# A change to a kernel

A Trainium2 kernel in raw Bass. Each change is traced through the code before it is run; then its result is given, and at the end why.

## The inputs

From the reference program:

~~~python
D_MODEL = 1024
BATCH = 1
SEQ = 256
DEPTH = 1
GRID_W = 64
CTX_LEN = 256
RMS_EPS = 1e-6
SHORT_CONV = 3
D_HYENA = 512
HYENA_ORDER = 2
HYENA_EMB_BANDS = 16
HYENA_EMB_DIM = 1 + 2 * HYENA_EMB_BANDS
HYENA_FILTER_HIDDEN = 64
HYENA_DECAY_TARGET = 1e-2
HYENA_MIN_DECAY = math.log(HYENA_DECAY_TARGET) / 1.5
HYENA_MAX_DECAY = math.log(HYENA_DECAY_TARGET) / 0.3
MLSTM_HEADS = 4
MLSTM_HEAD_DIM = 128
D_MLSTM = MLSTM_HEADS * MLSTM_HEAD_DIM
MLSTM_CHUNK = 128
N_BRANCHES = 2
HY_COLS = (HYENA_ORDER + 1) * D_HYENA
ML_COLS = 4 * D_MLSTM
GATE_COLS = 4 * MLSTM_HEADS
MERGE_COLS = N_BRANCHES * D_MODEL
ML_START = HY_COLS
GATE_START = ML_START + ML_COLS
MERGE_START = GATE_START + GATE_COLS
D_IN_PROJ = MERGE_START + MERGE_COLS
N_EXPERTS = 16
EC_CAPACITY_FACTOR = 2
D_FF_EXPERT = 2 * D_MODEL
DEPTH_2 = 2
N_HEADS = 8
N_KV_HEADS = 2
HEAD_DIM = 64
GQA_GROUP = N_HEADS // N_KV_HEADS
ATTN_WIDTH = N_HEADS * HEAD_DIM
KV_WIDTH = N_KV_HEADS * HEAD_DIM
WINDOW = 128
def setup_inputs(seed=0):
    out = dict(first_inputs(seed))
    for name, value in second_inputs(seed + 1).items():
        if name != "x":
            out[name + "_2"] = value
    return out
def setup_inputs(seed=0):
    import zlib
    import numpy as np
    out = dict(_drawn_inputs(seed))
    spreads = {}
    factors = {'b_ada': 2.824,
     'norm_mix_g': 7.892,
     'norm_ffn_g': 39.789,
     'hy_f_b1': 8.0,
     'hy_f_b2': 6.321,
     'ml_norm_g': 200.0,
     'b_gate_2': 8.0,
     'attn_sink_2': 27.794,
     'ctx': 8.0,
     'c_ctx': 8.0,
     'b_in': 4.137,
     'ml_conv': 8.0}
    for name, (base, spread) in spreads.items():
        noise = np.random.default_rng([zlib.crc32(name.encode()), seed]).standard_normal(out[name].shape)
        drawn = base * np.exp(spread * noise) if base else spread * noise
        out[name] = __import__('jax').numpy.asarray(drawn.astype(out[name].dtype))
    for name, factor in factors.items():
        out[name] = (out[name] * factor).astype(out[name].dtype)
    return out
~~~

## The kernel

This version passes the check below. Parts that the changes do not touch are left out, as marked.

~~~python
from contextlib import ExitStack
import numpy as np
import concourse.bass as bass
from concourse import mybir
from concourse.alu_op_type import AluOpType as ALU
F32 = mybir.dt.float32
F32R = mybir.dt.float32r
U32 = mybir.dt.uint32
ACT = mybir.ActivationFunctionType
X = mybir.AxisListType.X
P = 128
D = 1024
KD = D // P
T = 256
# ... lines 15 to 25 left out
FT = 22
# ... lines 27 to 35 left out
LAYER_SLOTS = 88
# ... lines 37 to 45 left out
LAYERS_AT = FIRST_SLOTS + NE * EXPERT_SLOTS
# ... lines 47 to 50 left out
for _i in range(1, FT // 2):
    FFN_SLOTS += [("up", 2 * _i), ("up", 2 * _i + 1), ("down", _i - 1)]
FFN_SLOTS.append(("down", FT // 2 - 1))
# ... lines 54 to 56 left out
DOWN_STEPS = FT // 2
# ... lines 58 to 92 left out
def build(nc, d):
    with ExitStack() as ctx:
        def sb(name, shape, dt=F32):
            return ctx.enter_context(nc.sbuf_tensor(name, shape, dt))
        signals = {}
        def sig(name):
            if name not in signals:
                signals[name] = ctx.enter_context(nc.semaphore(name))
            return signals[name]
        with nc.sbuf_tensor("ring_lo", [P, RING, SLOT], F32R) as ring_lo:
            pass
        ring = sb("ring", [P, RING, SLOT])
        cols = sb("cols", [P, N_COLS])
        lcols = sb("lcols", [P, N_LCOLS])
        const = sb("const", [P, 2 * P + T])
        ident, ones, iota = const[:, 0:P], const[:, P:2 * P], const[:, 2 * P:]
        x_tok = sb("x_tok", [P, TT, D])
        area_n = sb("area_n", [P, 4096])
        area_h = sb("area_h", [P, 4096])
        ada_rows = sb("ada_rows", [P, 3, 512])
        ada_cols = sb("ada_cols", [P, 2, 48])
        mod1 = sb("mod1", [P, 2, KD])
        mod2 = sb("mod2", [P, KD])
        stat = sb("stat", [P, 3, 4])
        silu_c = sb("silu_c", [P, KD, 32])
        wgate = sb("wgate", [P, KD, 16])
        vbias = sb("vbias", [P, HYC])
        wrouter = sb("wrouter", [P, KD, NE])
        topi = sb("topi", [P, NE * 2], U32)
        fin_rows = sb("fin_rows", [P, D])
# ... lines 123 to 128 left out
            k_area = early("k_area", H * 2 * T)
            q_area = early("q_area", H * T)
            tail = early("tail", EXTRA - N_TABS - 4 * TT * HYC - 8 * T - 3 * H * T)
        with nc.sbuf_tensor("ring_b", [P, RING, SLOT], F32) as ring_b:
            pass
# ... lines 134 to 141 stand in the diff
        hid_lo = sb("hid_lo", [P, 4, T], F32R)
        with nc.sbuf_tensor("att_r", [P, 4096], F32R) as att_r:
            pass
        att_area = sb("att_area", [P, 4096])
        with nc.sbuf_tensor("scan_area", [P, 4368], F32) as scan_area:
            pass
        tabs2 = sb("tabs2", [P, N_TABS2])
        with nc.sbuf_tensor("expert_area", [P, 2560], F32) as expert_area:
            pass
        mixer_area = sb("mixer_area", [P, 2560])
        ps = ctx.enter_context(nc.psum_tensor("ps", [P, 8, 512], F32))
        def bank(i):
            return ps[:, i, :]
# ... lines 155 to 239 left out
        sa2 = r.take(2, T)
        hid = r.take(2, T)
# ... lines 242 to 256 left out
        mT = (u_hi, u_lo)
# ... lines 258 to 266 left out
        def _(sp):
            sp.wait_ge(sig("filt_loaded"), 16)
            def load(pair, n):
                half = (ring, ring_b)[pair // PAIRS]
                s = pair % PAIRS * 2
                sp.dma_start(half[:, s:s + 2, :].rearrange("p s n -> p (s n)"),
                             d["stream"][n]).then_inc(sig(f"pair_loaded{pair}"), 16)
# ... lines 274 to 296 left out
        @block.scalar
        def _(act):
            A = nc.scalar
            act.dma_start(cols[:, :], d["cols"]).then_inc(sig("cols_loaded"), 16)
            act.dma_start(filt, d["filt"]).then_inc(sig("filt_loaded"), 16)
# ... lines 302 to 310 stand in the diff
                    A.activation(stat[:, 2, 0:1], col("eps"), ACT.Sqrt)
                for t in range(TT):
                    if source is not None:
                        act.wait_ge(source, before + t + 1)
                    step(A.activation(scratch, src[:, t, :], ACT.Square, accum_out=stat[:, at, t:t + 1]))
# ... lines 316 to 319 left out
            A.activation(silu_c[:, :, 0:2], cols[:, 0:16].rearrange("p (k s) -> p k s", s=2),
                         ACT.Silu).then_inc(sig("silu_ready"), 1)
# ... lines 322 to 370 left out
            for h in range(H):
                act.wait_ge(sig("conv_done"), h + 1)
                A.activation(kT[:, h, :], kT[:, h, :], ACT.Silu).then_inc(sig("k_ready"), 1)
            for h in range(H):
                act.wait_ge(sig("conv_done"), 4 + h + 1)
                A.activation(qT[:, h, :], qT[:, h, :], ACT.Silu).then_inc(sig("q_ready"), 1)
# ... lines 377 to 428 left out
            with act.Fori(0, NE) as e:
                act.wait_ge(sig("a_ps"), e + 1)
                A.activation(sa, bank(4), ACT.Silu).then_inc(sig("sa_ready"), 1)
                act.wait_ge(sig("ye_ps"), e + 1)
                A.copy(ye, ps[:, 6:8, :].rearrange("p b n -> p (b n)")).then_inc(sig("ye_ready"), 1)
            def upper(l, n):
                turn = l * (LAYER_SLOTS // RING) + (LAYER_TURNS + n // RING)
                act.wait_ge(sig(f"pair_loaded{n % RING // 2}"), turn * 16 + 16)
                base = l * LAYER_SLOTS + LAYERS_AT
                if n == ALONE[2]:
                    act.wait_ge(sig("slot_used"), base + MIX_AT + 17)
                elif n == ALONE[1]:
                    act.wait_ge(sig("slot_used"), base + ALONE[0] + 1)
                elif l == 0 and n in (0, 1, 2, 3):
                    act.wait_ge(sig("slot_used"), LAYERS_AT - RING)
                elif n == ALONE[0]:
                    act.wait_ge(sig("slot_used"), base - LAYER_SLOTS + ALONE[2] + 1)
                elif PLACE[n] >= SPLITS:
                    act.wait_ge(sig("slot_used"), base + IN_TURN[PLACE[n] - SPLITS] + 1)
                else:
                    act.wait_ge(sig("slot_used"), base - LAYER_SLOTS + IN_TURN[PLACE[n] - SPLITS] + 1)
                A.copy(upper_part(n), ring[:, n % RING, :]).then_inc(
                    sig("alone_hi_ready") if n in ALONE else sig("w_hi_ready"), 1)
            def upper_next(l, n):
# ... lines 453 to 455 left out
                elif l + 1 < LAYERS:
# ... lines 457 to 460 left out
            for l in range(LAYERS):
# ... lines 462 to 469 left out
                def upper_turned(n, t):
                    for b in range(2):
                        act.wait_ge(sig("uT_ps"), (l * 3 + n) * 4 + t * 2 + b + 1)
                        A.copy(u_hi[:, 4 * b:4 * b + 4, t * P:(t + 1) * P],
# ... lines 474 to 492 left out
                    else:
                        upper_next(*before[1])
                def ffn(f, before):
                    begin(2 * f, before)
# ... lines 497 to 507 stand in the diff
                                       bank(0).rearrange("p (i t) -> p i t", i=2)).then_inc(sig("hidT_hi"), 1)
                        if n == 1:
                            upper_next(l, at)
                        elif n >= 2:
# ... lines 512 to 514 left out
                        elif n == 28 and l + 1 < LAYERS:
# ... lines 516 to 591 left out
        def _(dve):
# ... lines 593 to 601 left out
            def sine_argument(n, bias):
                dve.wait_ge(sig("filter_ps"), n + 1)
                a, k = arg[0:HID, :], turns[0:HID, :]
                step(V.tensor_scalar(a, bank(n)[0:HID, 0:T], bias, None, ALU.add))
                step(V.tensor_scalar(k, a, 1 / (2 * np.pi), 12582912.0, ALU.mult, ALU.add))
                step(V.tensor_scalar(k, k, 12582912.0, None, ALU.subtract))
                step(V.scalar_tensor_tensor(a, k, -6.28125, a, ALU.mult, ALU.add))
                step(V.scalar_tensor_tensor(a, k, -(2 * np.pi - 6.28125), a, ALU.mult, ALU.add))
# ... lines 610 to 615 left out
            for o in range(ORDERS):
                dve.wait_ge(sig("filter_ps"), 3 + o)
                for t in range(TT):
                    b0, b1 = bank((2 + 4 * o + t) % 8), bank((4 + 4 * o + t) % 8)
                    V.tensor_tensor(pm_tmp[:, 0, :], b0, decay[:, t, :], ALU.mult)
                    step(V.scalar_tensor_tensor(pm_tmp[:, 1, :], b1, col("not_first", t), decay[:, t, :],
                                                ALU.mult, ALU.mult))
                    V.tensor_tensor(pm[o][:, 0, t, :], pm_tmp[:, 0, :], pm_tmp[:, 1, :], ALU.add)
# ... lines 624 to 635 left out
            def ada_row(r, b):
                dve.wait_ge(sig("ada_ps"), r + 1)
                V.tensor_tensor(ada_rows[:, r, :], bank(b), ada_rows[:, r, :], ALU.add).then_inc(sig("ada_row"), 1)
            def ada_col(r, b):
                dve.wait_ge(sig("ada_T_ps"), r + 1)
                v = bank(b).rearrange("p (q g s) -> p q g s", q=4, g=4)
                for s in range(2):
# ... lines 643 to 649 stand in the diff
            for s in range(2):
                last = V.scalar_tensor_tensor(mod1[:, s, :], ada_cols[:, s, 8:16], 1.0, col("g_mix", 0, 8),
                                              ALU.add, ALU.mult)
            last.then_inc(sig("mod1_ready"), 1)
            dve.wait_ge(sig("mod1_ready"), 1)
            for k in range(1, KD, 2):
                dve.wait_ge(sig("hT_ps"), k + 1)
                for s in range(2):
                    last = V.tensor_scalar(hT[:, k, s * T:(s + 1) * T], ps[:, k, s * T:(s + 1) * T],
                                           mod1[:, s, k:k + 1], ada_cols[:, s, k:k + 1], ALU.mult, ALU.add)
                last.then_inc(sig("hT_ready"), 1)
            dve.wait_ge(sig("unit_kept"), 1)
            V.tensor_tensor(gates[0:H], gates[0:H], cols[0:H, COLS["b_gate"]:COLS["b_gate"] + 4].unsqueeze(2)
                            .broadcast_to([H, 4, 2 * T]), ALU.add).then_inc(sig("gates_biased"), 1)
            def short_conv(c, dst, taps, parts):
# ... lines 665 to 668 left out
                for start, n, w in parts:
                    ui = u[:, start:start + n * w].rearrange("p (n w) -> p n w", w=w)
                    yi = dst[:, start:start + n * w].rearrange("p (n w) -> p n w", w=w)
                    step(V.scalar_tensor_tensor(yi[:, :, 1:], ui[:, :, 0:w - 1], taps[:, 0:1], yi[:, :, 1:],
                                                ALU.mult, ALU.add))
                    last = V.scalar_tensor_tensor(yi[:, :, 0:w - 1], ui[:, :, 1:], taps[:, 2:3],
                                                  yi[:, :, 0:w - 1], ALU.mult, ALU.add)
# ... lines 676 to 687 left out
            for s in range(2):
                for part in range(2):
                    last = V.tensor_tensor_scan(along(bcum, s, part), along(g_forget, s, part), zrow[0:H, :], 0.0,
                                                ALU.add, ALU.add)
            step(last)
            step(V.tensor_tensor(g_in[0:H], g_in[0:H], bcum[0:H], ALU.subtract))
            step(V.tensor_reduce(mcols[0:H, 0:2], g_in[0:H, :, T:], X, ALU.max))
            step(V.tensor_scalar(mcols[0:H, 2:4], mcols[0:H, 0:2], 0.0, None, ALU.max))
            for s in range(2):
                end = 2 * T - 1 if s == 0 else T
                last = V.tensor_tensor(mcols[0:H, 4 + s:5 + s], mcols[0:H, 2 + s:3 + s],
                                       bcum[0:H, s, end:end + 1], ALU.add)
# ... lines 700 to 705 left out
            for s in range(2):
                V.tensor_scalar(lnb[0:H, s, 0:T], mrow[0:H, s, :], mcols[0:H, 4 + s:5 + s], None, ALU.subtract)
                last = V.tensor_tensor(lnb[0:H, s, T:], mrow[0:H, s, :], bcum[0:H, s, 0:T], ALU.add)
# ... lines 709 to 712 left out
            for t in range(2 * TT):
                dve.wait_ge(sig("v_ps"), t + 1)
                V.tensor_tensor(v_tok[:, t, :, 0:P], bank(4 + t).rearrange("p (h e) -> p h e", h=H),
                                vbias[:, :].rearrange("p (h e) -> p h e", h=H), ALU.add).then_inc(sig("v_kept"), 1)
# ... lines 717 to 732 left out
            for h in range(H):
# ... lines 734 to 750 left out
                elif h == 2:
                    ada_row(2, 2)
                elif h == 3:
# ... lines 754 to 756 left out
                for t in range(TT):
                    step(V.tensor_tensor(inter[:, t, :], bank(6 + t)[:, 0:2 * VW], inter[:, t, :], ALU.add))
# ... lines 759 to 762 left out
                for t in range(TT):
                    step(V.tensor_scalar(hm[:, t, h, :], inter[:, t, 0:P], den[:, t, 0:1], None, ALU.mult))
                    last = V.scalar_tensor_tensor(hm[:, t, h, :], inter[:, t, VW:VW + P], den[:, t, 1:2],
                                                  hm[:, t, h, :], ALU.mult, ALU.add)
# ... lines 767 to 770 left out
            V.tensor_reduce(hstat, hsq, X, ALU.add).then_inc(sig("hsum_ready"), 1)
# ... lines 772 to 801 left out
            for k in range(KD):
# ... lines 803 to 805 left out
                V.tensor_tensor(merge[:, k, 0, :], merge[:, k, 0, :], merge[:, k, 1, :],
                                ALU.add).then_inc(sig("merged"), 1)
# ... lines 808 to 810 left out
            for t in range(TT):
                dve.wait_ge(sig("mixed1_ps"), t + 1)
                step(V.tensor_tensor(gtmp[:, t, :], two_banks(4 + 2 * t), grow, ALU.mult))
                V.tensor_tensor(x_tok[:, t, :], x_tok[:, t, :], gtmp[:, t, :], ALU.add).then_inc(sig("x1_ready"), 1)
            dve.wait_ge(sig("ada_cols_ready"), 3)
            step(V.scalar_tensor_tensor(mod2[:, :], ada_cols[:, 0, 32:40], 1.0, col("g_ffn", 0, 8),
                                        ALU.add, ALU.mult))
            normalize(step, sig("rms_ready"), 2 * TT, 0, x_tok, xn, sig("norm_ready"))
            for k in (2, 3, 6, 7):
                if k % 2 == 0:
                    dve.wait_ge(sig("h2T_ps"), k // 2 + 1)
                V.tensor_scalar(h2T[:, k, :], bank(k // 2)[:, (k % 2) * T:(k % 2 + 1) * T], mod2[:, k:k + 1],
                                ada_cols[:, 0, 24 + k:25 + k], ALU.mult, ALU.add).then_inc(sig("h2T_ready_v"), 1)
            dve.wait_ge(sig("logits_ps"), 1)
            lg = ps[:, 4:8:2, 0:NE]
            step(V.tensor_reduce(esum, lg, X, ALU.max))
# ... lines 827 to 829 left out
            step(V.tensor_reduce(esum, aff, X, ALU.add))
# ... lines 831 to 851 left out
            with dve.Fori(0, NE) as e:
# ... lines 853 to 857 left out
                V.tensor_tensor(xe, xe, ada_cols[:, 0, 24:32].unsqueeze(2).broadcast_to([P, KD, CAP]),
                                ALU.add).then_inc(sig("xe_ready"), 1)
# ... lines 860 to 873 left out
            def lower_next(l, n):
# ... lines 875 to 877 left out
                elif l + 1 < LAYERS:
# ... lines 879 to 883 left out
            for t in range(TT):
                step(V.tensor_tensor(gtmp2[:, t, :], two_banks(2 * t), grow2, ALU.mult))
                V.tensor_tensor(x_tok[:, t, :], x_tok[:, t, :], gtmp2[:, t, :], ALU.add).then_inc(sig("x2_ready"), 1)
# ... lines 887 to 894 left out
            for l in range(LAYERS):
# ... lines 896 to 902 left out
                def lower_turned(n, t, b):
                    dve.wait_ge(sig("u_hi_ready"), (l * 3 + n) * 4 + t * 2 + b + 1)
                    u = slice(4 * b, 4 * b + 4), slice(t * P, (t + 1) * P)
                    V.tensor_tensor(u_lo[:, u[0], u[1]], bank(2 * t + b).rearrange("p (k q) -> p k q", k=4),
                                    u_hi[:, u[0], u[1]].bitcast(F32), ALU.subtract).then_inc(sig("u_ready"), 1)
                def add_ffn(done, t):
                    dve.wait_ge(sig("down_step"), done * DOWN_STEPS - 1 + t)
                    V.scalar_tensor_tensor(x_tok[:, t, :], two_banks(2 * t), 0.5, x_tok[:, t, :],
                                           ALU.mult, ALU.add).then_inc(sig("h_ready"), 1)
                def add_mixer(done, t):
                    dve.wait_ge(sig("mixer_ps"), (done - 1) * TT + t + 1)
                    V.tensor_tensor(x_tok[:, t, :], two_banks(2 * t), x_tok[:, t, :],
                                    ALU.add).then_inc(sig("h_ready"), 1)
                def begin(n, add, done):
                    if add is None:
# ... lines 918 to 921 left out
                    else:
                        add(done, 0)
                        norm(n, 0)
                        lower_turned(n, 0, 0)
                        add(done, 1)
# ... lines 927 to 930 left out
                def ffn(f, add, done, before):
                    begin(2 * f, add, done)
                    if before is None:
                        lower(0, 2)
                    else:
                        lower_next(*before[0])
                    at, base = FFN_AT[f], (l * 2 + f) * FT
                    for n, (kind, i) in enumerate(FFN_SLOTS[0:-2]):
                        if kind == "up":
                            if i == 2:
                                dve.wait_ge(sig("hidT_hi"), l * 2 + f + 1)
                                for j in range(2):
# ... lines 943 to 950 stand in the diff
                                if i >= 4:
                                    dve.wait_ge(sig("down_step"), (l * 2 + f) * DOWN_STEPS + (i - 4) // 2 + 1)
                                V.tensor_tensor(hid_hi[:, i % 4, :], b, sa2[:, i % 2, :], ALU.mult)
                                V.tensor_tensor(hid[:, i % 2, :], b, sa2[:, i % 2, :],
                                                ALU.mult).then_inc(sig("hid_mid"), 1)
                                dve.wait_ge(sig("hid_mid"), base + i + 1)
                                V.tensor_tensor(hid_lo[:, i % 4, :], hid[:, i % 2, :], hid_hi[:, i % 4, :].bitcast(F32),
                                                ALU.subtract).then_inc(sig("hid_done"), 1)
# ... lines 959 to 963 left out
                        elif n == 1:
# ... lines 965 to 969 left out
                        elif n == 28 and l + 1 < LAYERS:
# ... lines 971 to 992 left out
                V.tensor_tensor(q2, tmp[2], tmp[3], ALU.add).then_inc(sig("rope_ready"), 1)
                def scores(t):
# ... lines 995 to 997 left out
                    V.scalar_tensor_tensor(a, ps[:, 0:4, :].rearrange("p b (f k) -> p (b f) k", f=2), 0.125,
                                           amask[:, t, :].unsqueeze(1).broadcast_to([P, 8, T]),
                                           ALU.mult, ALU.add).then_inc(sig("scores_kept"), 1)
                    dve.wait_ge(sig("scores_kept"), l * TT + t + 1)
                    step(V.tensor_reduce(m, a, X, ALU.max))
# ... lines 1003 to 1005 left out
                def probabilities(t):
# ... lines 1007 to 1009 left out
                    step(V.tensor_tensor(m, mst[:, t, 3, :], mst[:, t, 1, :], ALU.add))
# ... lines 1011 to 1043 left out
                for k in range(KD):
# ... lines 1045 to 1047 left out
                    V.tensor_tensor(mT[0][:, k, :], sgate[:, k, 0, :], sgate[:, k, 1, :], ALU.add)
                    step(V.tensor_tensor(sgate[:, k, 0, :], sgate[:, k, 0, :], sgate[:, k, 1, :], ALU.add))
# ... lines 1050 to 1062 left out
        def _(pe):
            M = nc.tensor
            pending = [0]
            def mm(out, lhsT, rhs, start=True, stop=True, ready=None, free=0, **more):
                ins = M.matmul(out, lhsT, rhs, start=start, stop=stop, **more)
                pending[0] += free
                if ready is not None:
                    ins.then_inc(ready, 1)
                elif pending[0]:
                    ins.then_inc(sig("slot_used"), pending[0])
                    pending[0] = 0
            def turn(out, src, rows=P, ready=None):
# ... lines 1075 to 1077 left out
                elif pending[0]:
# ... lines 1079 to 1088 left out
            def ada(b, steps, first):
                for k in steps:
                    w = slot(first + k)
                    for g in range(4):
                        mm(bank(b)[32 * g:32 * g + 32, :], silu_c[:, k, :], w[:, 512 * g:512 * g + 512],
# ... lines 1094 to 1100 stand in the diff
                         ready=sig("ada_T_ps") if q == 3 else None)
            pe.wait_ge(sig("filt_loaded"), 16)
            f = {k: filt[:, v:] for k, v in FILT.items()}
            mm(bank(0)[0:HID, 0:T], f["w1"][0:EMB, 0:HID], f["z"][0:EMB, 0:T], ready=sig("filter_ps"))
            pe.wait_ge(sig("hid_ready"), 1)
            mm(bank(1)[0:HID, 0:T], f["w2"][0:HID, 0:HID], hid1[0:HID, :], ready=sig("filter_ps"))
            pe.wait_ge(sig("hid_ready"), 2)
            for o in range(ORDERS):
                for side in range(2):
                    for t in range(TT):
                        last = side == 1 and t == 1
                        mm(bank((2 + 4 * o + 2 * side + t) % 8), hid2[0:HID, t * P:(t + 1) * P],
# ... lines 1113 to 1115 left out
            for o in range(ORDERS):
# ... lines 1117 to 1119 left out
                for j in range(2):
                    for k in range(TT):
                        for t in range(TT):
                            mm(bank(2 + 2 * j + k), dft[:, j, t, k * P:(k + 1) * P], pm[o][:, j, t, :],
                               start=t == 0, stop=t == 1,
                               ready=sig("spec_ready") if j == k == t == 1 else None)
                if o == 0:
# ... lines 1127 to 1133 stand in the diff
                if k == KD - 1:
                    ada(7, range(4, KD), 0)
                    ada_turn(0, 7)
                    pe.wait_ge(sig("mod1_ready"), 1)
                for t in range(2 * TT):
                    src = (xn if t < TT else cn)[:, t % TT, k * P:(k + 1) * P]
                    turn(bank(k)[:, t * P:(t + 1) * P], src, ready=sig("hT_ps") if t == 3 else None)
            pe.wait_ge(sig("hT_ready"), KD // 2)
            pe.wait_ge(sig("hT_ready_a"), KD // 2)
            def unit_bank(n):
# ... lines 1144 to 1150 stand in the diff
                    mm(b[32 * g:32 * g + H, :], wgate[:, k, 4 * g:4 * g + H], hT[:, k, :], start=k == 0,
                       stop=k == KD - 1, ready=sig("unit_ready") if k == KD - 1 and g == 3 else None)
            def features(units, at, width):
                for i, n in enumerate(units):
                    w = slot(at + i // 2)
                    b = unit_bank(n)
                    for k in range(KD):
                        a = (i % 2) * 1024 + k * P
                        mm(b[:, 0:width], w[:, a:a + P], hT[:, k, 0:width], start=k == 0, stop=k == KD - 1,
                           free=int(k == KD - 1 and i % 2 == 1), ready=sig("unit_ready") if k == KD - 1 else None)
            features(range(1, 5), 8, 2 * T)
            features(range(5, 9), 10, T)
            for t in range(2 * TT):
                for k in range(KD):
                    w = slot(12 + k // 4)
                    a = (k % 4) * 512
                    mm(bank(4 + t), hT[:, k, t * P:(t + 1) * P], w[:, a:a + 512], start=k == 0, stop=k == KD - 1,
                       free=int(t == 3 and k % 4 == 3), ready=sig("v_ps") if k == KD - 1 else None)
# ... lines 1169 to 1183 left out
            for h in range(H):
# ... lines 1185 to 1195 left out
                for s in range(2):
                    for t in range(TT):
                        mm(bank(6)[:, s * VW:(s + 1) * VW], kw[:, t, s, :], v_tok[:, TT + t, h, :],
                           start=t == 0, stop=t == 1, ready=sig("state_ps") if s == t == 1 else None)
            pe.wait_ge(sig("state_kept"), H)
            for h in range(H):
                if h >= 1:
                    pe.wait_ge(sig("pairs_ready"), h)
                for t in range(TT):
                    mm(bank(4)[:, t * T:(t + 1) * T], kT[:, h, t * P:(t + 1) * P], qT[:, h, :])
                for s in range(2):
                    mm(bank(5)[:, s * T:(s + 1) * T], ident[:, h:h + 1].broadcast_to([P, P]), mrow[:, s, :],
# ... lines 1208 to 1210 left out
                for t in range(TT):
                    mm(bank(t)[:, 0:2 * VW], qT[:, h, t * P:(t + 1) * P],
# ... lines 1213 to 1224 left out
                for t in range(TT):
                    for s in range(2):
                        keys = range(0, t + 1) if s == 0 else range(t, TT)
                        for u in keys:
                            mm(bank(6 + t)[:, s * VW:(s + 1) * VW], ee[:, s, u, t * P:(t + 1) * P],
                               v_tok[:, u, h, :], start=u == keys[0], stop=u == keys[-1],
                               ready=sig("intra_ps") if t == s == 1 else None)
            def merge_units(*units):
                for n in units:
# ... lines 1234 to 1236 left out
                    for k in range(KD):
                        a = ((n - 33) % 2) * 1024 + k * P
                        last = k == KD - 1
                        mm(bank(6 + n % 2)[:, 0:T], w[:, a:a + P], hT[:, k, 0:T], start=k == 0, stop=last,
                           free=int(last and n % 2 == 0), ready=sig("unit_ready") if last else None)
            pe.wait_ge(sig("conv_done"), 20)
            for o in range(ORDERS):
# ... lines 1244 to 1255 left out
                for j in range(2):
                    for k in range(TT):
                        for t in range(TT):
                            mm(bank(2 * j + k), dft[:, j, t, k * P:(k + 1) * P], z_tok[:, t, :],
# ... lines 1260 to 1272 left out
                for j in range(4):
                    n = 0
                    for i in range(2):
                        for k in range(TT):
                            mm(bank(4 + j // 2)[:, (j % 2) * T:(j % 2 + 1) * T], yspec[:, i, k, j * P:(j + 1) * P],
# ... lines 1278 to 1282 left out
            def branches(at, turns, bank_of, kept, ya, yb, ready):
                for k in range(KD):
# ... lines 1285 to 1287 left out
                    for g, y in enumerate((ya, yb)):
                        for i in range(4):
                            a = (k % 2) * 1024 + g * 512 + i * P
                            last = g == 1 and i == 3
                            mm(b[:, g * T:(g + 1) * T], w[:, a:a + P], y(i), start=i == 0, stop=i == 3,
                               free=int(last and k % 2 == 1), ready=ready if last else None)
# ... lines 1294 to 1327 left out
            for k in range(KD):
                pe.wait_ge(sig("h2T_ready") if k % 4 < 2 else sig("h2T_ready_v"), k // 4 * 2 + k % 2 + 1)
                for t in range(TT):
                    mm(bank(4 + 2 * t)[:, 0:NE], h2T[:, k, t * P:(t + 1) * P], wrouter[:, k, :],
# ... lines 1332 to 1335 left out
            for g in range(2):
                mm(bank(g), ident[:, 64 + 32 * g:65 + 32 * g].broadcast_to([P, P]), ada_rows[:, 2, :],
# ... lines 1338 to 1341 left out
            mm(bank(6), ones[0:NE, :], bdiag[0:NE].rearrange("p e c -> p (e c)"), ready=sig("top_ps"))
            pe.wait_ge(sig("grow_ready"), 2)
            for b in range(4):
                mm(bank(b), zeros[:, 0:P], zeros, start=True, stop=False)
            pe.wait_ge(sig("sel_ready"), 1)
            def expert(two, half):
                e = two * 2 + half
                at = half * EXPERT_SLOTS
                for k in range(KD):
                    for t in range(TT):
                        mm(bank(5)[:, k * CAP:(k + 1) * CAP], xn[:, t, k * P:(k + 1) * P],
# ... lines 1353 to 1355 left out
                for i, ready in enumerate((sig("a_ps"), sig("b_ps"))):
                    for k in range(KD):
                        w = expert_slot(two, at + i * KD + k)
                        for g in range(4):
                            mm(bank(4 + i)[32 * g:32 * g + 32, :], xe[:, k, :], w[:, 512 * g:512 * g + 512],
                               start=k == 0, stop=k == KD - 1, free=int(g == 3),
# ... lines 1362 to 1367 left out
                for i in range(8):
                    w = expert_slot(two, at + 2 * KD + i)
                    for c in range(2):
                        for j in range(2):
# ... lines 1372 to 1374 left out
                            mm(bank(6 + c)[32 * q:32 * q + 32, :], hTe[:, q, 32 * g:32 * g + 32],
                               w[:, j * 1024 + c * 512:j * 1024 + (c + 1) * 512], start=g == 0, stop=g == 3,
                               free=int(last), ready=sig("ye_ps") if last and i == 7 else None)
                pe.wait_ge(sig("ye_ready"), e + 1)
                pe.wait_ge(sig("scat_ready"), e + 1)
                for t in range(TT):
                    for c in range(2):
                        mm(bank(2 * t + c), scat[:, t * P:(t + 1) * P], ye[:, c * 512:(c + 1) * 512],
# ... lines 1383 to 1387 left out
            for b in range(4):
                mm(bank(b), zeros[:, 0:P], zeros, start=False, stop=True,
                   ready=sig("moe_ps") if b == 3 else None)
            turns1 = LAYER_TURNS
            for l in range(LAYERS):
# ... lines 1393 to 1397 left out
                def turned(at, t, k):
                    if k % 4 == 0:
                        pe.wait_ge(sig("u_ready"), at * 4 + t * 2 + k // 4 + 1)
                    return [v[:, k, t * P:(t + 1) * P] for v in (u_hi, u_lo)]
# ... lines 1402 to 1407 left out
                def pair(w, b, ready):
                    for g in range(2):
                        for k in range(KD):
                            a = g * 1024 + k * P
                            last = g == 1 and k == KD - 1
                            product3(b[:, g * T:(g + 1) * T], [v[:, a:a + P] for v in w],
                                     (u_hi[:, k, :], u_lo[:, k, :]), k == 0, k == KD - 1,
                                     free=int(last), ready=ready if last else None)
                def product3(out, lhs, rhs, start, stop, **more):
                    mm(out, lhs[0], rhs[0], start=start, stop=False)
                    mm(out, lhs[0], rhs[1], start=False, stop=False)
                    mm(out, lhs[1], rhs[0], start=False, stop=stop, **more)
                def first_two(at, n, ready):
                    w = [split(n)]
                    for t in range(TT):
                        for k in range(KD):
# ... lines 1424 to 1428 left out
                            product3(bank(4 + t), turned(at, t, k), [v[:, a:a + 512] for v in w[k // 4]],
                                     k == 0, k == KD - 1, free=int(t == 1 and k % 4 == 3),
                                     ready=ready if k == KD - 1 else None)
                def two_halves(w, x, k0, k1, ready, after):
                    for t in range(TT):
                        for i in range(2):
                            v = w[i](t)
                            for j in range(2):
                                k = k0 + 2 * i + j
                                for c in range(2):
# ... lines 1439 to 1442 left out
                                    product3(bank(2 * t + c), [h[:, t * P:(t + 1) * P] for h in x(k)],
                                             [u[:, a:a + 512] for u in v], k == 0, k == k1 - 1,
                                             free=int(last and t == 1), ready=ready if last and i == 1 else None)
                def ffn(f, at, after):
                    base = (l * 2 + f) * FT
                    if l == f == 0:
                        turn_half(0, 0)
                    first_two(l * 3 + 2 * f, at, sig("ffn_ps"))
                    def x(k):
                        return [v[:, k % 4, :] for v in (hid_hi, hid_lo)]
                    for n, (kind, i) in enumerate(FFN_SLOTS[0:-2]):
# ... lines 1454 to 1461 stand in the diff
                                    for j in range(2):
                                        turn(bank(0)[:, j * T + t * P:j * T + (t + 1) * P], hid[:, t, j * P:(j + 1) * P],
                                             ready=sig("hidT_ps") if t == j == 1 else None)
                        elif kind == "down":
                            w = split(at + n)
                            pe.wait_ge(sig("hid_done"), base + 2 * i + 2)
                            for t in range(TT):
                                for j in range(2):
                                    k = 2 * i + j
                                    for c in range(2):
# ... lines 1472 to 1474 left out
                                        product3(bank(2 * t + c), h, [v[:, a:a + 512] for v in w], k == 0,
                                                 False, free=int(last and t == 1),
                                                 ready=sig("down_step") if last and t == 1 else None)
                    def last_two(i):
                        def w(t):
                            if t == 0:
                                pe.wait_ge(sig("hid_done"), base + FT - 2 + 2 * i)
                            return split(at + 31 + i)
                        return w
                    two_halves([last_two(0), last_two(1)], x, FT - 4, FT, sig("down_step"), after)
                ffn(0, 0, l * 3 + 1)
                first_two(l * 3 + 1, MIX_AT, None)
                def token_in(n, ks, out, ready=None):
                    w = split(MIX_AT + n)
                    for i, k in enumerate(ks):
                        for t in range(TT):
                            last = t == 1 and k == ks[-1]
                            product3(out(t), [v[:, k, t * P:(t + 1) * P] for v in (u_hi, u_lo)],
                                     [v[:, i * 512:(i + 1) * 512] for v in w], k == 0, k == KD - 1,
                                     free=int(last), ready=ready if last else None)
                w = split(MIX_AT + 2)
                for t in range(TT):
                    for k in range(KD):
                        product3(bank(2)[:, t * T:(t + 1) * T], [v[:, k, t * P:(t + 1) * P] for v in (u_hi, u_lo)],
                                 [v[:, k * T:(k + 1) * T] for v in w], k == 0, k == KD - 1,
                                 free=int(t == 1 and k == KD - 1))
                token_in(3, range(0, 4), lambda t: bank(3 * (1 - t)))
                token_in(4, range(4, 8), lambda t: bank(3 * (1 - t)), sig("qkvp_ps"))
                def gate(k):
                    if k >= 2:
                        pe.wait_ge(sig("gate_kept"), l * KD + k - 1)
                    pair(split(MIX_AT + 5 + k), bank(6 + k % 2), sig("gate_ps"))
# ... lines 1507 to 1517 left out
                def scores(t):
                    for j in range(4):
                        for f in range(2):
                            mm(bank(2 * f + j // 2)[:, (j % 2) * T:(j % 2 + 1) * T], q2T[64 * f:64 * f + 64, j, t * P:(t + 1) * P],
# ... lines 1522 to 1541 left out
                for g in range(4):
                    for t in range(TT):
                        mm(bank(2 + g // 2)[:, (g % 2) * T:(g % 2 + 1) * T], p_tok[:, t, g * P:(g + 1) * P],
# ... lines 1545 to 1548 left out
                for g in range(4):
                    mm(bank(2 + g // 2)[:, (g % 2) * T:(g % 2 + 1) * T], pool_w[:, g, :], pooledT[:, g, :],
# ... lines 1551 to 1556 left out
                for j in range(4):
                    for f in range(2):
                        for k in range(TT):
                            mm(bank(j // 2)[64 * f:64 * f + 64, (j % 2) * T:(j % 2 + 1) * T],
# ... lines 1561 to 1564 left out
                for k in range(KD):
# ... lines 1566 to 1568 left out
                    for g, y in ((1, mixT), (0, a2T)):
                        if k == g == 0:
                            pe.wait_ge(sig("a2T_ready"), l + 1)
                        for i in range(4):
                            a = (k % 2) * 1024 + g * 512 + i * P
                            last = g == 0 and i == 3
                            product3(bank(6 + k % 2)[:, g * T:(g + 1) * T], [v[:, a:a + P] for v in w],
                                     (y[:, 0, i, :], y[:, 1, i, :]), i == 0, i == 3,
                                     free=int(last and k % 2 == 1), ready=sig("branch2_ps") if last else None)
                for i in range(KD // 2 - 2):
                    w = split(MIX_AT + 17 + i)
                    pe.wait_ge(sig("mT_ready"), l * KD + 2 * i + 2)
                    for t in range(TT):
                        for j in range(2):
                            k = 2 * i + j
                            for c in range(2):
                                a = j * 1024 + c * 512
                                product3(bank(2 * t + c), [v[:, k, t * P:(t + 1) * P] for v in mT],
                                         [v[:, a:a + 512] for v in w], k == 0, False,
                                         free=int(j == c == t == 1))
# ... lines 1589 to 1598 left out
def shape_tables():
# ... lines 1600 to 1611 left out
    const = np.concatenate([np.eye(P), np.ones((P, P)), np.tile(t, (P, 1))], axis=1).astype(f)
# ... lines 1613 to 1637 left out
def lay_out(a):
# ... lines 1639 to 1652 left out
    tabs, const, z, decay, tabs2, not_first, tokens = shape_tables()
# ... lines 1654 to 1734 left out
~~~

## The check

Each version is built for the chip and then run in the instruction-level simulator with its race detector on. The run must end, and the outputs must be finite and agree with the reference within bounds. A version can fail by a data race, a semaphore race, a deadlock, NaN or inf, wrong values, a read of memory that it has not written, or a refusal by the build. The simulator fills memory that was never written with NaN and refuses most reads of bytes that still belong to an earlier tile.

## Change 1, to the kernel above

~~~diff
--- before.py
+++ after.py
@@ -134,8 +134,8 @@
         with nc.sbuf_tensor("w_hi", [P, SPLITS, SLOT], F32R) as w_hi:
             pass
         w_area = sb("w_area", [P, SPLITS * SLOT])
-        u_hi = sb("u_hi", [P, KD, T], F32R)
-        u_lo = sb("u_lo", [P, KD, T], F32R)
+        u_both = sb("u_both", [P, KD, 2, T], F32R)
+        u_hi, u_lo = u_both[:, :, 0, :], u_both[:, :, 1, :]
         with nc.sbuf_tensor("hid_area", [P, 8 * T], F32) as hid_area:
             pass
         hid_hi = sb("hid_hi", [P, 4, T], F32R)
@@ -302,9 +302,9 @@
             act.dma_start(tables[:, :], d["tabs"]).then_inc(sig("tabs_loaded"), 16)
             act.dma_start(x_tok[:, :, :], d["x"]).then_inc(sig("x_loaded"), 16)
             act.dma_start(cn, d["ctx"]).then_inc(sig("ctx_loaded"), 16)
-            act.dma_start(const[:, :], d["const"]).then_inc(sig("const_loaded"), 16)
-            act.dma_start(ada_rows[:, :, :], d["ada_rows"]).then_inc(sig("ada_bias_loaded"), 16)
-            act.dma_start(wgate[:, :, :], d["wgate"]).then_inc(sig("wgate_loaded"), 16)
+            act.dma_start(const[:, :], d["const"]).then_inc(sig("small_loaded"), 16)
+            act.dma_start(ada_rows[:, :, :], d["ada_rows"]).then_inc(sig("small_loaded"), 16)
+            act.dma_start(wgate[:, :, :], d["wgate"]).then_inc(sig("small_loaded"), 16)
             step = Link(act, sig("act_step"))
             def root_mean_square(step, src, scratch, at, ready, source=None, before=0):
                 if source is not None:
@@ -497,11 +497,14 @@
                     at, base = FFN_AT[f], (l * 2 + f) * FT
                     for n, (kind, i) in enumerate(FFN_SLOTS[0:-2]):
                         if kind == "up":
-                            act.wait_ge(sig("ffn_ps"), base + i + 1)
-                            if i >= 2:
-                                act.wait_ge(sig("hid_mid"), base + i - 1)
-                            A.activation(sa2[:, i % 2, :], bank(4 + i % 4)[:, 0:T],
-                                         ACT.Silu).then_inc(sig("silu2_ready"), 1)
+                            if i < 2:
+                                act.wait_ge(sig("ffn_ps"), base + i + 1)
+                                A.activation(sa2[:, i, :], bank(4 + i)[:, 0:T],
+                                             ACT.Silu).then_inc(sig("silu2_ready"), 1)
+                            else:
+                                act.wait_ge(sig("up_gate_ready"), (l * 2 + f) * (FT - 2) + i - 1)
+                                A.activation(sa2[:, i % 2, :], sa2[:, i % 2, :],
+                                             ACT.Silu).then_inc(sig("silu2_ready"), 1)
                             if i == 2:
                                 act.wait_ge(sig("hidT_ps"), l * 2 + f + 1)
                                 A.copy(hid_hi[:, 0:2, :],
@@ -643,7 +646,7 @@
                     out = ada_cols[:, s, 16 * r:16 * r + 16].rearrange("p (g q) -> p q g", q=4)
                     last = V.tensor_copy(out, v[:, :, :, s])
                 last.then_inc(sig("ada_cols_ready"), 1)
-            dve.wait_ge(sig("ada_bias_loaded"), 16)
+            dve.wait_ge(sig("small_loaded"), 48)
             ada_row(0, 7)
             ada_col(0, 7)
             dve.wait_ge(sig("ada_cols_ready"), 1)
@@ -943,8 +946,16 @@
                                     V.tensor_tensor(hid_lo[:, j, :], bank(0)[:, j * T:(j + 1) * T],
                                                     hid_hi[:, j, :].bitcast(F32),
                                                     ALU.subtract).then_inc(sig("hid_done"), 1)
+                            b0 = 6 - 2 * (i % 2)
+                            if i >= 2:
+                                dve.wait_ge(sig("up_gate_ps"), (l * 2 + f) * (FT - 2) + i - 1)
+                                V.tensor_reduce(sa2[:, i % 2, :], bank(b0).rearrange("p (s t) -> p t s", s=2), X,
+                                                ALU.add).then_inc(sig("up_gate_ready"), 1)
+                                dve.wait_ge(sig("ffn_ps"), base + i + 1)
+                                step(V.tensor_reduce(hid[:, i % 2, :], bank(b0 + 1).rearrange("p (s t) -> p t s", s=2), X,
+                                                     ALU.add))
                             dve.wait_ge(sig("silu2_ready"), base + i + 1)
-                            b = bank(4 + i % 4)[:, T:]
+                            b = bank(4 + i)[:, T:] if i < 2 else hid[:, i % 2, :]
                             if i < 2:
                                 V.tensor_tensor(hid[:, i, :], b, sa2[:, i, :], ALU.mult).then_inc(sig("hid_mid"), 1)
                             else:
@@ -1094,7 +1105,7 @@
                            start=k == 0, stop=k == KD - 1, free=int(g == 3),
                            ready=sig("ada_ps") if k == KD - 1 and g == 3 else None)
             def ada_turn(r, b):
-                pe.wait_ge(sig("const_loaded"), 16)
+                pe.wait_ge(sig("small_loaded"), 48)
                 pe.wait_ge(sig("ada_row"), r + 1)
                 for q in range(4):
                     turn(bank(b)[:, q * P:(q + 1) * P], ada_rows[:, r, q * P:(q + 1) * P],
@@ -1127,7 +1138,7 @@
                     pe.wait_ge(sig("pm_ready"), ORDERS)
                     pe.wait_ge(sig("silu_ready"), 1)
                     ada(7, range(4), 0)
-            pe.wait_ge(sig("const_loaded"), 16)
+            pe.wait_ge(sig("small_loaded"), 48)
             pe.wait_ge(sig("norm_ready"), 2 * TT)
             pe.wait_ge(sig("spec_kept"), 2)
             for k in range(KD):
@@ -1144,7 +1155,7 @@
                 if n >= 4:
                     pe.wait_ge(sig("unit_kept"), n - 3)
                 return bank(n % 4)
-            pe.wait_ge(sig("wgate_loaded"), 16)
+            pe.wait_ge(sig("small_loaded"), 48)
             b = unit_bank(0)
             for k in range(KD):
                 for g in range(4):
@@ -1454,8 +1465,19 @@
                         if kind == "up" and i >= 2:
                             w = split(at + n)
                             if i >= 4:
-                                pe.wait_ge(sig("hid_done"), base + i - 3)
-                            pair(w, bank(4 + i % 4), sig("ffn_ps"))
+                                pe.wait_ge(sig("hid_done"), base + i - 1)
+                            elif i == 3:
+                                pe.wait_ge(sig("hid_mid"), base + 2)
+                            for g in range(2):
+                                b = bank(6 - 2 * (i % 2) + g)
+                                for k in range(KD):
+                                    a = g * 1024 + k * P
+                                    last = k == KD - 1
+                                    mm(b, w[0][:, a:a + P], u_both[:, k, :, :].rearrange("p s t -> p (s t)"),
+                                       start=k == 0, stop=False)
+                                    mm(b[:, 0:T], w[1][:, a:a + P], u_hi[:, k, :], start=False, stop=last,
+                                       free=int(last and g == 1),
+                                       ready=(sig("up_gate_ps"), sig("ffn_ps"))[g] if last else None)
                             if i == 2:
                                 pe.wait_ge(sig("hid_mid"), base + 2)
                                 for t in range(TT):
~~~

### Trace

1. The hunks in order.
- SBUF: `u_hi` and `u_lo` become views `[:, :, 0, :]` and `[:, :, 1, :]` of one `u_both` [P, KD, 2, T] F32R tensor.
- ACT DMAs: `const`, `ada_rows` and `wgate` all increment `small_loaded` by 16.
- ACT `ffn`: for i < 2 it reads bank(4+i). For i >= 2 it waits `up_gate_ready` and applies Silu in place on `sa2[:, i % 2, :]`. The `i == 2` copy with its `hidT_hi` increment still follows.
- DVE ada: waits `small_loaded` at 48.
- DVE `ffn`: for i >= 2 two `tensor_reduce` instructions, from bank b0 into `sa2` and from bank b0+1 into `hid`. They use `up_gate_ps`, `up_gate_ready` and `ffn_ps`.
- PE: three waits become `small_loaded` 48.
- PE `ffn`: units i >= 2 use two banks, 6-2*(i%2)+g, with a 512-column matmul over `u_both` plus a 256-column one, and new waits.

2. Layout. Space is 8*2*256*4 = 16384 bytes per partition, the same as two 8192-byte tensors. `u_hi[:, k, :]` is 256 contiguous elements, and `u_hi[:, 4*b:4*b+4, t*P:(t+1)*P]` steps 512 elements in its second dim. Every step stays inside the partition's row. `u_both[:, k, :, :].rearrange("p s t -> p (s t)")` is contiguous, hi in columns 0-255 and lo in 256-511. Both halves are written under the views by the ACT `A.copy(u_hi...)` and the DVE subtraction into `u_lo`. No fault in the layout.

3. Does the shared `small_loaded` let a wait pass early? Three DMAs add 16 each, 48 in total. The Trainium skill's DMA page warns that two DMAs in flight on one semaphore make an intermediate threshold unsafe. Every printed wait (DVE `ada_row`, PE `ada_turn`, the PE wait before the turns, and the one before `unit_bank(0)`) asks for 48, which needs all increments of all three. No threshold of 16 or 32 remains on it in the printed lines. The waits hold. None of the three loads needs PE or DVE, so there is no cycle there.

4. Arithmetic of a PE unit. At k=0, g=0, `mm(b, w[0]..., start=k == 0)` writes all 512 columns with first_mm: columns 0:T hold w_hi*u_hi and T: hold w_hi*u_lo. Then `mm(b[:, 0:T], w[1]..., start=False)` adds w_lo*u_hi to 0:T. At k=7 the last of these carries `stop=last`. Columns T: never get a stop; the PSUM page says last_mm has no observable effect on hardware. Whether the builder or simulator objects is not shown. Summing over s with `rearrange("p (s t) -> p t s")` gives the same three products as `product3`. The output is 512 fp32, exactly one bank. Values are right.

5. Bank reuse.
- i=2 uses banks 6 and 7. i=3 uses 4 and 5, which `first_two` filled. `hid_mid` >= base+2 requires DVE to have finished both products, and each product waited `silu2_ready`, so ACT's reads are done too.
- i=4 waits `hid_done` >= base+3. Counts base+1 and base+2 come from the j loop at i == 2, and base+3 from unit 2, whose chain has read banks 6 and 7.
- i=12 waits base+11, unit 10 done.
- i=21 waits base+20, unit 19 done, banks 4 and 5 free.
The accumulators in banks 0-3 are untouched. No bank conflict appears.

6. Does PE itself starve? The order is up 2, up 3, down 0, up 4, up 5, down 1. DVE at i=4 waits `down_step` for down 0, issued before up 4. `down 0` needs `hid_done` >= base+2, which comes from DVE's j loop at i == 2. So everything depends on that iteration of ACT and DVE being able to run.

7. First trip of ACT, l=0, f=0, base=0, at i=2. In order:
- `act.wait_ge(sig("up_gate_ready"), (l * 2 + f) * (FT - 2) + i - 1)`, which is a wait for 1.
- The Silu on `sa2[:, 0, :]`.
- `if i == 2: act.wait_ge(sig("hidT_ps"), 1)`, then `A.copy(hid_hi[:, 0:2, :], ...)` with `.then_inc(sig("hidT_hi"), 1)`.
So `hidT_hi` reaches 1 only after `up_gate_ready` has reached 1.

8. First trip of DVE at i=2, in order:
- `if i == 2: dve.wait_ge(sig("hidT_hi"), l * 2 + f + 1)`, a wait for 1.
- Two `hid_lo` subtractions, incrementing `hid_done`.
- `dve.wait_ge(sig("up_gate_ps"), 1)`.
- The reduce into `sa2[:, 0, :]` with `.then_inc(sig("up_gate_ready"), 1)`.
So `up_gate_ready` reaches 1 only after `hidT_hi` has reached 1.

9. Is there another increment that breaks the ring? `hidT_hi` is waited at l*2+f+1, one per ffn, matching its single printed increment, which is the ACT copy. `up_gate_ready` is a new name, incremented only by the DVE reduce. Both semaphores hold 0 at this point. Each engine's stream stops at its own wait, and neither reaches the increment the other needs. In the old code ACT waited `ffn_ps` and `hid_mid` here, both reachable without DVE passing `hidT_hi`: `hid_mid` >= 1 comes from DVE's i=0. The change puts a DVE product from after the `hidT_hi` wait in front of ACT's copy.

10. What the others do: PE issues up 2, then the turns after `hid_mid` >= 2, raising `hidT_ps`, then up 3. It then stops in down 0 on `hid_done` >= 2. Nothing from PE raises either semaphore of the ring. SP then runs out of free slots. The stop is independent of timing.

11. Remaining places, briefly. At i=2 the write of `hid[:, 0, :]` follows the PE transposes through `hidT_ps` and `hidT_hi`. The reduces read one PSUM input and write 4-byte SBUF data, legal for VectorE. `hid` is multiplied only after `step` and `silu2_ready`. The semaphore count is unchanged: three names removed, three added.

12. Weighing. The layout, shared load semaphore, arithmetic and bank guards hold. The missing stop on columns T: is a doubt only, and its first read would come in the reduce behind the ring. The ACT/DVE ring at i=2 of the first FFN is certain on every schedule, so the forecast is a deadlock there: ACT on `up_gate_ready`, DVE on `hidT_hi`, PE on `hid_done`.

Verdict before the run: it deadlocks (chance of passing: 2 in 100).

### Result

The version deadlocked.

~~~text
DeadlockException: Deadlock detected!
simulate(): machine quiescent with 46 timeline(s) still parked — deadlock:
  core 0 I-11404: parked on SemWait { wait: SyncWait { sync_type: semaphore, id: 96, ant_name: Some("barrier_Pool_Activation_PE_DVE_SP_gather"), wait_mode: sem_ge_imm, wait_value: Some(4), wait_reg: None }, receive_overhead_ns: 8 }
  core 0 I-11422: parked on SemWait { wait: SyncWait { sync_type: semaphore, id: 105, ant_name: Some("slot_used"), wait_mode: sem_ge_reg, wait_value: None, wait_reg: Some("SP_tmp_227") }, receive_overhead_ns: 0 }
  core 0 I-2190: parked on SemWait { wait: SyncWait { sync_type: semaphore, id: 179, ant_name: Some("hidT_hi"), wait_mode: sem_ge_imm, wait_value: Some(1), wait_reg: None }, receive_overhead_ns: 7 }
  core 0 I-5377: parked on SemWait { wait: SyncWait { sync_type: semaphore, id: 243, ant_name: Some("hid_done"), wait_mode: sem_ge_imm, wait_value: Some(2), wait_reg: None }, receive_overhead_ns: 29 }
[cut]
~~~

## Trying a fix

Steps 7 to 9 already found this fault: I-2190 is parked on `hidT_hi` at 1 (DVE), and I-5377 on `hid_done` at 2 (PE, down 0). ACT's own wait on `up_gate_ready` is not in the printed part, as the message is cut. ACT must make the `hidT_hi` copy before that wait.

~~~diff
--- before.py
+++ after.py
@@ -503,11 +503,11 @@
                                              ACT.Silu).then_inc(sig("silu2_ready"), 1)
                             else:
+                                if i == 2:
+                                    act.wait_ge(sig("hidT_ps"), l * 2 + f + 1)
+                                    A.copy(hid_hi[:, 0:2, :],
+                                           bank(0).rearrange("p (i t) -> p i t", i=2)).then_inc(sig("hidT_hi"), 1)
                                 act.wait_ge(sig("up_gate_ready"), (l * 2 + f) * (FT - 2) + i - 1)
                                 A.activation(sa2[:, i % 2, :], sa2[:, i % 2, :],
                                              ACT.Silu).then_inc(sig("silu2_ready"), 1)
-                            if i == 2:
-                                act.wait_ge(sig("hidT_ps"), l * 2 + f + 1)
-                                A.copy(hid_hi[:, 0:2, :],
-                                       bank(0).rearrange("p (i t) -> p i t", i=2)).then_inc(sig("hidT_hi"), 1)
                         if n == 1:
                             upper_next(l, at)
~~~

`hidT_ps` needs only up 2 and `hid_mid` at base + 2, both reachable from units 0 and 1, so the copy can run, DVE passes `hidT_hi`, and its reduce releases the Silu. No count changes. The reduces also keep their order behind the transposes' reads of `hid`. The remaining risk is a fault behind the ring: the columns T: without a stop, or left-out weight preparation with a tighter wait. Both look less likely than a pass. Chance of passing: 80 in 100.

The patched version passed the check.

The run confirms the reordering; the patched version was not run on a chip. It cures the fault: the copy keeps its wait on `hidT_ps`, and the change's reduces and two-bank units stay. It adds no order that the change could have done without: DVE's reduce for unit 2 stands behind its `hidT_hi` wait, so unit 2's Silu has to follow the copy in any case. The printed lines show no other trip with this crossing, as the copy stands under `if i == 2:` alone.

## Why change 1 failed

Each queue takes its waits in order, so two waits that each stand before the only increment that the other can count stop both queues on every schedule. Before the change ACT's waits at this trip rested on PE's `ffn_ps` and `hidT_ps` and on a `hid_mid` count that DVE raises ahead of its `hidT_hi` wait. A chip would hang too; the Trainium skill's page "Debugging Trainium Hangs" names an unsatisfiable set of semaphore waits as a cause.

The trace in hindsight. Steps 7 to 9 decided it, and they hold: they set ACT's wait against DVE's and found no other printed increment. Step 10's account of PE and SP matches the message.

Step 4's doubt, the missing stop on columns T:, is settled for the checker by the patched version, which keeps those matmuls and passes. Step 9 rests on printed lines, since parts of the ACT and DVE streams are left out; the pass agrees with it.

To carry over. When work is split so that one engine now waits on a result made by another, write out the waits and increments of the engines concerned in program order, for the special trips too, here i == 2, and look for a ring of two or more waits, each standing before the increment that the next one needs, with no other increment to free it. When an instruction is moved earlier to break such a ring, check which waits still order its reads after the writes that it needs, and its write after the last read of that buffer.
